# A change to a kernel

A Trainium2 kernel in raw Bass. Each change is traced through the code before it is run; then its result is given, and at the end why.

## The inputs

From the reference program:

~~~python
D_MODEL = 2048
BATCH = 1
SEQ = 128
DEPTH = 1
DEC_BATCH = 1
DEC_SEQ = 256
PAST_LEN = 128
GRID_W = 64
N_HEADS = 16
N_KV_HEADS = 4
HEAD_DIM = D_MODEL // N_HEADS
Q_WIDTH = N_HEADS * HEAD_DIM
KV_WIDTH = N_KV_HEADS * HEAD_DIM
HY_WIDTH = D_MODEL // 2
HY_SHORT_K = 3
HY_EMB_DIM = 33
HY_FILTER_HIDDEN = 64
HY_FAST_DECAY = 0.3
HY_SLOW_DECAY = 1.5
HY_DECAY_TARGET = 1e-2
N_BRANCH = 2
IN_WIDTH = Q_WIDTH + 2 * KV_WIDTH + 3 * HY_WIDTH + N_BRANCH * D_MODEL
N_EXPERTS = 16
EXPERT_FF = D_MODEL // 2
CAPACITY_FACTOR = 2
Q_BLOCK = 128
ROPE_THETA = 10000.0
NORM_EPS = 1e-6
kernel_name = 'hybrid_diffusion_attn_hyena_ec_step'
~~~

The reference program's inputs, by name, type and shape:

~~~text
x_prompt: float32 [1, 128, 2048]
x_sample: float32 [1, 256, 2048]
cache_k_ctx: float32 [1, 1, 128, 4, 128]
cache_v_ctx: float32 [1, 1, 128, 4, 128]
c: float32 [1, 2048]
c_ctx: float32 [2048]
w_ada: float32 [1, 2048, 12288]
b_ada: float32 [1, 12288]
g_pre_mix: float32 [1, 2048]
g_post_mix: float32 [1, 2048]
g_pre_ffn: float32 [1, 2048]
g_post_ffn: float32 [1, 2048]
w_in: float32 [1, 2048, 10240]
q_norm_g: float32 [1, 128]
k_norm_g: float32 [1, 128]
w_attn_o: float32 [1, 2048, 2048]
hy_conv_w: float32 [1, 3, 3072]
hy_conv_b: float32 [1, 3072]
hy_f1_w: float32 [1, 33, 64]
hy_f1_b: float32 [1, 64]
hy_sin_freq: float32 [1, 64]
hy_f2_w: float32 [1, 64, 64]
hy_f2_b: float32 [1, 64]
hy_f3_w: float32 [1, 64, 2048]
hy_skip: float32 [1, 1024]
w_hy_o: float32 [1, 1024, 2048]
w_out: float32 [1, 2048, 2048]
w_router: float32 [1, 2048, 16]
w_exp_gate: float32 [1, 16, 2048, 1024]
w_exp_up: float32 [1, 16, 2048, 1024]
w_exp_down: float32 [1, 16, 1024, 2048]
~~~

## The kernel

This version passes the check below. Parts that the changes do not touch are left out, as marked.

~~~python
from contextlib import ExitStack
import math
import numpy as np
import concourse.bass as bass
from concourse import mybir
F32 = mybir.dt.float32
ALU = mybir.AluOpType
ACT = mybir.ActivationFunctionType
AX_X = mybir.AxisListType.X
ds = bass.ds
P = 128
D = 2048
KT = D // P
NC_ = 512
HK = 8
TC, TL = 128, 256
T = TC + TL
MT = T // P
SEG = ((0, TC), (TC, T))
NH, NKV, HD = 16, 4, 128
GRP = NH // NKV
KVW = NKV * HD
HYW = D // 2
HYT = HYW // P
PAST = 128
NE = 16
FF = D // 2
CAPC, CAPL = 2 * TC // NE, 2 * TL // NE
SLOTS = CAPC + CAPL
EPS = 1e-6
SCALE = HD ** -0.5
HF = 64
HE = 33
MAGIC = 1.5 * 2.0 ** 23
TWO_PI = 2.0 * math.pi
PI_A = 6.28125
PI_B = float(np.float32(np.round((TWO_PI - PI_A) * 2 ** 20) / 2 ** 20))
PI_C = float(np.float32(TWO_PI - PI_A - PI_B))
PI_IN = 3.1415925
ADA_A = 8
SHIFT1, SCALE1, GATE1, SHIFT2, SCALE2, GATE2 = range(6)
C_COND, C_BADA, C_GPRE1, C_GPOST1, C_GPRE2, C_GPOST2, C_CW, C_CB, C_SKIP = 0, 32, 128, 144, 160, 176, 192, 264, 288
N_COLS = 296
T_ID, T_SEL2, T_SEL16, T_SLOT = 0, 128, 130, 146
N_TABS = 178
def build(nc, x_prompt, x_sample, cache_k, cache_v, cols, w_ada, w_in, qk_g, w_attn_o, f1_w, f_vec, f2_w,
# ... lines 47 to 49 left out
    with ctx:
        def sb(name, n):
            return ctx.enter_context(nc.sbuf_tensor(name, [P, n], F32))
        def sem(name):
            return ctx.enter_context(nc.semaphore(name))
        def view(t, off, *dims):
            n = int(np.prod(dims))
            v = t[:, off:off + n]
            if len(dims) == 1:
                return v
            names = "abcd"[:len(dims)]
            return v.rearrange(f"p ({' '.join(names)}) -> p {' '.join(names)}",
                               **{k: d for k, d in zip(names[1:], dims[1:])})
        ring_t = sb("ring", 4 * HK * NC_)
        RA, RB, RC = sb("RA", MT * D), sb("RB", MT * D), sb("RC", MT * D)
        RE, RF, RG = sb("RE", 2 * MT * D), sb("RF", 3072), sb("RG", 2048)
        KC = sb("KC", N_COLS + N_TABS)
        MODS = sb("MODS", 192 + 64 + 64)
        SM = sb("SM", 136)
        ring = view(ring_t, 0, 4, HK, NC_)
        col = KC[:, 0:N_COLS]
        ident = KC[:, N_COLS + T_ID:N_COLS + T_ID + P]
# ... lines 72 to 82 left out
        q_st = view(RA, 0, MT, GRP, HD)
        k_st = view(RA, 1536, 4, HD)
        v_st = view(RA, 2048, 4, HD)
        qT = view(RA, 2560, GRP, T)
        kT = view(RA, 4096, NC_)
        res = view(RA, 0, MT, D)
        hT = view(RB, 0, KT, T)
        scat = view(RB, 0, NE, T)
        xn = view(RC, 0, MT, D)
        Z = view(RC, 0, 3, 2, NC_)
# ... lines 93 to 95 left out
        oT = view(RC, 0, NH, T)
        mix = view(RC, 0, MT, D)
        facc = view(RC, 0, MT, D)
# ... lines 99 to 107 left out
        qkN = view(RE, 0, MT, D + KVW)
        vN = view(RE, 7680, 4, KVW)
        kcN = view(RE, 9728, KVW)
        prob = view(RE, 10240, 2, 2 * 384 + TC)
        sg = view(RE, 0, 2 * KT, T)
        xeT = view(RE, 0, KT, NE, SLOTS)
# ... lines 114 to 117 left out
        x_cur = view(RF, 0, KT, SLOTS)
        s_cur = view(RF, 768, T)
        hTe = view(RF, 1152, HK, SLOTS)
# ... lines 121 to 124 left out
        probT = view(RG, 1024, 896)
# ... lines 126 to 131 left out
        act_s, h_s = view(RG, 0, NC_), view(RG, 512, NC_)
        ye = view(RG, 1024, 2, NC_)
# ... lines 134 to 137 left out
        mx = view(SM, 36, 2, 3)
        nb = view(SM, 42, 2, 3)
        rs = view(SM, 48, 2, 3)
        ri = view(SM, 54, 2, 3)
# ... lines 142 to 145 left out
        PS = ctx.enter_context(nc.psum_tensor("PS", [P, 8, 512], F32))
        def bank(b, n=512, off=0, p0=0, p1=P):
            return PS[p0:p1, b, off:off + n]
        landed = [sem(f"landed{j}") for j in range(4)]
        blocks_used = sem("blocks_used")
        small_in, x_in, filt_in, dft_in, qk_in, cache_in, xres_in, wr_in = (
            sem(n) for n in ("small_in", "x_in", "filt_in", "dft_in", "qk_in", "cache_in", "xres_in", "wr_in"))
# ... lines 153 to 161 left out
        qkv_raw, q_ms, q_rstd, qk_done, v_done, rope_done = (
            sem(n) for n in ("qkv_raw", "q_ms", "q_rstd", "qk_done", "v_done", "rope_done"))
        staged, at_trq, at_qT, at_kT, at_s, at_max, at_exp, at_norm, at_trp, at_pa, at_pb, at_o, at_oc = (
            sem(n) for n in ("staged", "at_trq", "at_qT", "at_kT", "at_s", "at_max", "at_exp", "at_norm",
# ... lines 166 to 177 left out
        facc_zero, xe_st, sc_st, e_silu, e_h, e_htr, e_hT, e_yc, e_sc, e_acc = (
            sem(n) for n in ("facc_zero", "xe_st", "sc_st", "e_silu", "e_h", "e_htr", "e_hT", "e_yc", "e_sc",
                             "e_acc"))
        sumsq4, ms4, rstd4, diag2_ready, g2_bc, g2_used, y_ready = (
            sem(n) for n in ("sumsq4", "ms4", "rstd4", "diag2_ready", "g2_bc", "g2_used", "y_ready"))
        B_HY = ADA_A // 2
        B_QKV = B_HY + 6
        B_GA = B_QKV + 6
        B_GB = B_GA + 4
        B_AO = B_GB + 2
        B_HO = B_AO + 2
        B_WO = B_HO + 1
        B_EX = B_WO + 2
        def block(w, h, c):
            return w[h * HK * P:(h + 1) * HK * P, ds(c * NC_, NC_)].rearrange("(k p) n -> p k n", p=P)
        blk = ctx.enter_context(nc.Block())
        @blk.sync
        def _(sp):
            def turn(b, parts):
                for j, (w, h, c) in enumerate(parts):
                    if b is not None:
                        sp.wait_ge(blocks_used, b * 4 + (j - 3))
                    sp.dma_start(ring[:, j], block(w, h, c)).then_inc(landed[j], 16)
            turn(None, [(w_ada, 0, 0), (w_ada, 1, 0), (w_ada, 0, 1), (w_ada, 1, 1)])
            with sp.Fori(1, ADA_A // 2) as i:
                turn(i, [(w_ada, 0, 2 * i), (w_ada, 1, 2 * i), (w_ada, 0, 2 * i + 1), (w_ada, 1, 2 * i + 1)])
            for base, ada0, in0, n in ((B_HY, 8, 6, 6), (B_QKV, 14, 0, 6), (B_GA, 20, 12, 4)):
                with sp.Fori(0, n) as i:
                    turn(i + base, [(w_ada, 0, i + ada0), (w_ada, 1, i + ada0),
                                    (w_in, 0, i + in0), (w_in, 1, i + in0)])
            for base, w, c0 in ((B_GB, w_in, 16), (B_AO, w_attn_o, 0)):
                with sp.Fori(0, 2) as i:
                    turn(i + base, [(w, 0, 2 * i + c0), (w, 1, 2 * i + c0),
                                    (w, 0, 2 * i + (c0 + 1)), (w, 1, 2 * i + (c0 + 1))])
            turn(B_HO, [(w_hy_o, 0, c) for c in range(4)])
            with sp.Fori(0, 2) as i:
                turn(i + B_WO, [(w_out, 0, 2 * i), (w_out, 1, 2 * i),
                                (w_out, 0, 2 * i + 1), (w_out, 1, 2 * i + 1)])
            with sp.Fori(0, NE) as e:
                def rows(w, n_rows, h, c):
                    return w[ds(e * n_rows + h * HK * P, HK * P), c * NC_:(c + 1) * NC_] \
                        .rearrange("(k p) n -> p k n", p=P)
                for n in range(2):
                    for j, (w, h) in enumerate(((w_gate, 0), (w_up, 0), (w_gate, 1), (w_up, 1))):
                        sp.wait_ge(blocks_used, e * 12 + (4 * (B_EX + n) + j - 3))
                        sp.dma_start(ring[:, j], rows(w, D, h, n)).then_inc(landed[j], 16)
                for j in range(4):
                    sp.wait_ge(blocks_used, e * 12 + (4 * (B_EX + 2) + j - 3))
                    sp.dma_start(ring[:, j], rows(w_down, FF, 0, j)).then_inc(landed[j], 16)
            for m in range(MT):
                sp.wait_ge(y_ready, m + 1)
                dst = y_prompt if m == 0 else y_sample[(m - 1) * P:m * P, :]
                sp.dma_start(dst, res[:, m, :]).then_inc(out_done, 16)
            sp.wait_ge(out_done, 16 * (MT + 2))
        @blk.tensor
        def _(pe):
            mm, trp = nc.tensor.matmul, nc.tensor.transpose
            def ada(b, j0, rows_bank):
                for h in range(2):
                    pe.wait_ge(landed[j0 + h], b * 16 + 16)
                    for k in range(HK):
                        kk, g = h * HK + k, k % 4
                        last = mm(bank(rows_bank, p0=32 * g, p1=32 * g + 32), condS[:, kk, :],
                                  ring[:, j0 + h, k, :], start=kk < 4, stop=kk >= KT - 4)
                    last.then_inc(blocks_used, 1)
            def ada_cols(c, which):
                pe.wait_ge(rows_copied, c + 1)
                src = rowbuf if which == 0 else tmp
                for j in range(4):
                    last = mm(PS[:, 6, ds(c * 8 + 2 * j, 2)], src[:, j * P:(j + 1) * P], sel2,
                              start=True, stop=True)
                last.then_inc(cols_done, 1)
            def channels(b, j0, b0, rhs):
                for h in range(2):
                    pe.wait_ge(landed[j0 + h], b * 16 + 16)
                    for k in range(HK):
                        for c in range(4):
                            last = mm(bank(b0 + c, T), ring[:, j0 + h, k, c * P:(c + 1) * P],
                                      rhs[:, h * HK + k, :], start=(h == 0 and k == 0),
                                      stop=(h == 1 and k == HK - 1))
                    last.then_inc(blocks_used, 1)
            def tokens(b, j0, b0, lhs):
                for h in range(2):
                    pe.wait_ge(landed[j0 + h], b * 16 + 16)
                    for k in range(HK):
                        for m in range(MT):
                            last = mm(bank(b0 + m), lhs[:, h * HK + k, m * P:(m + 1) * P],
                                      ring[:, j0 + h, k, :], start=(h == 0 and k == 0),
                                      stop=(h == 1 and k == HK - 1))
                    last.then_inc(blocks_used, 1)
# ... lines 268 to 362 left out
            def scores(g, j):
                b0 = 2 * (j % 2)
                mm(bank(b0, 384), qT[:, j, TC:TC + P], kT[:, TC:], start=True, stop=True)
                mm(bank(b0, TC, 384), qT[:, j, 0:TC], kT[:, 0:TC], start=True, stop=True)
                mm(bank(b0 + 1, 384), qT[:, j, TC + P:T], kT[:, TC:], start=True, stop=True).then_inc(at_s, 1)
            with pe.Fori(0, NKV) as g:
                pe.wait_ge(staged, g + 1)
                for j in range(GRP):
                    for m in range(MT):
                        last = trp(bank(j, P, m * P), q_st[:, m, j, :], ident)
                    last.then_inc(at_trq, 1)
                for m in range(4):
                    last = trp(bank(4, P, m * P), k_st[:, m, :], ident)
                last.then_inc(at_trq, 1)
                pe.wait_ge(at_qT, g * 4 + 4)
                pe.wait_ge(at_kT, g + 1)
                scores(g, 0)
                for j in range(GRP):
                    if j + 1 < GRP:
                        if j >= 1:
                            pe.wait_ge(at_exp, g * 4 + j)
                        scores(g, j + 1)
                    pe.wait_ge(at_norm, g * 4 + (j + 1))
                    for kt in range(3):
                        for qt in range(2):
                            o = kt * 256 + qt * P
                            last = trp(bank(4 + o // 512, P, o % 512),
                                       prob[:, j % 2, qt * 384 + kt * P:qt * 384 + (kt + 1) * P], ident)
                    last = trp(bank(5, P, 256), prob[:, j % 2, 768:896], ident)
                    last.then_inc(at_trp, 1)
                    pe.wait_ge(at_pa, g * 4 + (j + 1))
                    pe.wait_ge(at_pb, g * 4 + (j + 1))
                    b = 6 + j % 2
                    if j >= 2:
                        pe.wait_ge(at_oc, g * 4 + (j - 1))
                    mm(bank(b, TC), v_st[:, 0, :], probT[:, 768:896], start=True, stop=True)
                    for kt in range(3):
                        last = mm(bank(b, TL, TC), v_st[:, 1 + kt, :], probT[:, kt * 256:(kt + 1) * 256],
                                  start=kt == 0, stop=kt == 2)
                    last.then_inc(at_o, 1)
                pe.wait_ge(at_oc, g * 4 + 4)
# ... lines 404 to 409 left out
            with pe.Fori(0, 2) as i:
                for a in range(2):
                    pe.wait_ge(gate_sig, i * 8 + (17 if a == 0 else 13))
                    channels(i + B_GB, 2 * a, 4 * a, hT)
            pe.wait_ge(gate_sig, 33)
# ... lines 415 to 433 left out
            def broadcast_gates(ready, done, used):
                for n in range(8):
                    pe.wait_ge(ready, n + 1)
                    if n >= 2:
                        pe.wait_ge(used, n - 1)
                    mm(bank(6 + n % 2), ones, diag[:, n % 2, :], start=True, stop=True).then_inc(done, 1)
# ... lines 440 to 489 left out
            pe.wait_ge(gat_ca, KT)
            pe.wait_ge(facc_zero, 1)
            with pe.Fori(0, NE) as e:
                pe.wait_ge(xe_st, e + 1)
                for n in range(2):
                    for h in range(2):
                        pe.wait_ge(landed[2 * h], e * 48 + 16 * (B_EX + n + 1))
                        pe.wait_ge(landed[2 * h + 1], e * 48 + 16 * (B_EX + n + 1))
                        for k in range(HK):
                            for u in range(2):
# ... lines 500 to 502 left out
                                if k == HK - 1:
                                    last.then_inc(blocks_used, 1)
                for n in range(2):
                    pe.wait_ge(e_h, e * 2 + (n + 1))
                    for j in range(4):
                        o, src, i_ = bank(3, SLOTS, (4 * n + j) * SLOTS), h_s[0:SLOTS, j * P:(j + 1) * P], \
                            ident[0:SLOTS, 0:SLOTS]
                        last = mm(o, src, i_, start=True, stop=True) if j == 0 else trp(o, src, i_)
                    last.then_inc(e_htr, 1)
                pe.wait_ge(e_hT, e + 1)
                for i in range(2):
                    pe.wait_ge(landed[2 * i], e * 48 + 16 * (B_EX + 3))
                    pe.wait_ge(landed[2 * i + 1], e * 48 + 16 * (B_EX + 3))
                    for k in range(HK):
                        for u in range(2):
                            last = mm(bank(2 + i, p0=64 * u, p1=64 * u + SLOTS), hTe[:, k, :],
                                      ring[:, 2 * i + u, k, :], start=k == 0, stop=k == HK - 1)
                            if k == HK - 1:
                                last.then_inc(blocks_used, 1)
                pe.wait_ge(sc_st, e + 1)
                for i in range(2):
                    pe.wait_ge(e_yc, e * 2 + (i + 1))
                    for m in range(MT):
                        for u in range(2):
                            n = (i * MT + m) * 2 + u
                            if n >= 4:
                                pe.wait_ge(e_acc, e * 12 + (n - 3))
                            mm(bank(4 + n % 4), s_cur[64 * u:64 * u + SLOTS, m * P:(m + 1) * P],
                               ye[64 * u:64 * u + SLOTS, i, :], start=True, stop=True).then_inc(e_sc, 1)
                pe.wait_ge(e_acc, e * 12 + 12)
            broadcast_gates(diag2_ready, g2_bc, g2_used)
        @blk.scalar
        def _(act):
            A = nc.scalar.activation
# ... lines 537 to 561 left out
            def rows(used, src_bank, dst):
                act.wait_ge(blocks_used, used)
                A(dst, bank(src_bank), ACT.Copy).then_inc(rows_copied, 1)
# ... lines 565 to 602 left out
            rows(4 * B_QKV + 22, 7, rowbuf)
            act.wait_ge(blocks_used, 4 * B_QKV + 24)
            for m in range(MT):
                A(vN[:, m, :], bank(m), ACT.Copy).then_inc(v_done, 1)
            act.wait_ge(v_done, MT)
            act.dma_start(state_v, vN[:, 0, :]).then_inc(out_done, 16)
            act.wait_ge(qk_done, 5)
            act.dma_start(state_k, qkN[:, 0, D:D + KVW]).then_inc(out_done, 16)
            with act.Fori(0, NKV) as g:
                for j in range(GRP):
                    act.wait_ge(at_trq, g * 5 + (j + 1))
                    A(qT[:, j, :], bank(j, T), ACT.Copy).then_inc(at_qT, 1)
                for j in range(GRP):
                    p = j % 2
                    act.wait_ge(at_max, g * 4 + (j + 1))
                    if j >= 2:
                        act.wait_ge(at_trp, g * 4 + (j - 1))
                    A(prob[:, p, 0:384], bank(2 * p, 384), ACT.Exp, bias=nb[:, p, 0:1], scale=SCALE,
                      accum_out=rs[:, p, 0:1])
                    A(prob[:, p, 384:768], bank(2 * p + 1, 384), ACT.Exp, bias=nb[:, p, 1:2], scale=SCALE,
                      accum_out=rs[:, p, 1:2])
                    A(prob[:, p, 768:896], bank(2 * p, TC, 384), ACT.Exp, bias=nb[:, p, 2:3], scale=SCALE,
                      accum_out=rs[:, p, 2:3])
                    act.drain()
                    act.nop().then_inc(at_exp, 1)
                    act.wait_ge(at_trp, g * 4 + (j + 1))
                    if j >= 1:
                        act.wait_ge(at_o, g * 4 + j)
                    A(probT[:, 0:512], bank(4), ACT.Copy).then_inc(at_pa, 1)
                    act.wait_ge(at_o, g * 4 + (j + 1))
                    A(oT[:, ds(g * 4 + j, 1), :], bank(6 + p, T), ACT.Copy).then_inc(at_oc, 1)
            act.wait_ge(at_oc, NH)
            act.dma_start(res[:, 0, :], x_prompt).then_inc(xres_in, 16)
            act.dma_start(res[:, 1:3, :], x_sample.rearrange("(m p) d -> p m d", p=P)).then_inc(xres_in, 16)
            act.wait_ge(out_done, 32)
            act.nop().then_inc(gate_sig, 1)
            with act.Fori(0, 4) as i:
                act.wait_ge(cols_done, i + 20)
                rows(i * 4 + (4 * B_GA + 2), 7, rowbuf)
                act.wait_ge(blocks_used, i * 4 + (4 * B_GA + 4))
                for j in range(4):
                    A(sg[:, ds(i * 4 + j, 1), :], bank(j, T), ACT.Sigmoid).then_inc(gate_sig, 1)
# ... lines 645 to 686 left out
            with act.Fori(0, NE) as e:
                for n in range(2):
                    act.wait_ge(blocks_used, e * 12 + (4 * (B_EX + n) + 4))
                    if n:
                        act.wait_ge(e_h, e * 2 + 1)
                    A(act_s[0:SLOTS, :], bank(n, p1=SLOTS), ACT.Silu).then_inc(e_silu, 1)
                for i in range(2):
                    act.wait_ge(blocks_used, e * 12 + (4 * (B_EX + 2) + 2 * i + 2))
                    for u in range(2):
                        last = A(ye[64 * u:64 * u + SLOTS, i, :], bank(2 + i, p0=64 * u, p1=64 * u + SLOTS),
                                 ACT.Copy)
                    last.then_inc(e_yc, 1)
            for m in range(MT):
                act.wait_ge(e_acc, 12 * NE)
                A(sq_scr, facc[:, m, :], ACT.Square, accum_out=ss[:, m:m + 1]).then_inc(sumsq4, 1)
                act.drain()
        @blk.gpsimd
        def _(pool):
            g_ = nc.gpsimd
            g_.memset(condS[:, :, :], 0.0).then_inc(cond_ready, 1)
            g_.memset(neghalf, -0.5)
            pool.drain()
            def inv_root(src_sem, n, cols_, done):
                pool.wait_ge(src_sem, n)
                g_.tensor_tensor(rstd[:, 0:cols_], ss[:, 0:cols_], neghalf[:, 0:cols_],
                                 ALU.pow).then_inc(done, 1)
            inv_root(ms1, 1, MT, rstd1)
            with pool.Fori(0, 5) as i:
                pool.wait_ge(q_ms, i + 1)
                g_.tensor_tensor(rstd, ss, neghalf, ALU.pow).then_inc(q_rstd, 1)
            pool.wait_ge(qk_done, 5)
            pool.wait_ge(v_done, MT)
            pool.wait_ge(cache_in, 32)
            with pool.Fori(0, NKV) as g:
                g_.tensor_copy(q_st[:, :, :, :].rearrange("p m j d -> p m (j d)"), qkN[:, :, ds(g * 512, 512)])
                g_.tensor_copy(k_st[:, 0:3, :], qkN[:, :, ds(g * HD + D, HD)])
                g_.tensor_copy(k_st[:, 3, :], kcN[:, ds(g * HD, HD)])
                g_.tensor_copy(v_st[:, :, :], vN[:, :, ds(g * HD, HD)])
                pool.drain()
                g_.memset(SM[:, 120:121], 0.0).then_inc(staged, 1)
                pool.wait_ge(at_o, g * 4 + 4)
            inv_root(ms2, 1, MT, rstd2)
            pool.wait_ge(mod3_read, 1)
            g_.memset(wr[:, :, :], 0.0)
            g_.memset(ones, 1.0).then_inc(wr_zero, 1)
            pool.wait_ge(wr_zero, 1)
            pool.dma_start(wr[:, :, 0:NE], w_router.rearrange("(k p) e -> p k e", p=P)).then_inc(wr_in, 16)
            inv_root(ms3, 1, MT, rstd3s)
            pool.wait_ge(gat_lv, KT)
            pool.wait_ge(gat_ca, KT)
            g_.memset(facc[:, :, :], 0.0).then_inc(facc_zero, 1)
            pool.wait_ge(sg_cp, 12)
            with pool.Fori(0, NE) as e:
                g_.tensor_copy(x_cur[:, :, :], xeT[:, :, ds(e, 1), :].rearrange("p k o s -> p k (o s)"))\
                    .then_inc(xe_st, 1)
                g_.tensor_copy(s_cur, scat[:, ds(e, 1), :].rearrange("p o t -> p (o t)")).then_inc(sc_st, 1)
                pool.wait_ge(e_sc, e * 12 + 12)
            g_.memset(ones, 1.0).then_inc(wr_zero, 1)
            inv_root(ms4, 1, MT, rstd4)
        @blk.vector
        def _(dve):
            V = nc.vector
            ts_, tt, stt = V.tensor_scalar, V.tensor_tensor, V.scalar_tensor_tensor
            def mean_square(sem_in, n_in, cols_, width, done):
                dve.wait_ge(sem_in, n_in)
                ts_(ss[:, 0:cols_], ss[:, 0:cols_], 1.0 / width, EPS, ALU.mult, ALU.add).then_inc(done, 1)
# ... lines 753 to 790 left out
            def read_mods(lo, hi, n):
                dve.wait_ge(cols_done, n)
                tt(mod[:, lo:hi, :], PS[:, 6, 2 * lo:2 * hi].rearrange("p (a c) -> p a c", c=2),
                   col[:, C_BADA + lo:C_BADA + hi].unsqueeze(2).to_broadcast([P, hi - lo, 2]), ALU.add)
                dve.drain()
            def gains(dst, part, gain, add):
                stt(out=dst, in0=mod[:, part * KT:(part + 1) * KT, :], scalar=add,
                    in1=col[:, gain:gain + KT].unsqueeze(2).to_broadcast([P, KT, 2]), op0=ALU.add, op1=ALU.mult)
# ... lines 799 to 900 left out
            dve.drain()
            V.memset(SM[:, 121:122], 0.0).then_inc(mod2_read, 1)
            with dve.Fori(0, NKV) as g:
                dve.wait_ge(at_trq, g * 5 + 5)
                V.tensor_copy(kT, bank(4)).then_inc(at_kT, 1)
                def maxima(j):
                    p = j % 2
                    dve.wait_ge(at_s, g * 4 + (j + 1))
                    V.reduce_max(mx[:, p, 0:1], bank(2 * p, 384), AX_X)
                    V.reduce_max(mx[:, p, 1:2], bank(2 * p + 1, 384), AX_X)
                    V.reduce_max(mx[:, p, 2:3], bank(2 * p, TC, 384), AX_X)
                    dve.drain()
                    ts_(nb[:, p, :], mx[:, p, :], -SCALE, None, ALU.mult).then_inc(at_max, 1)
                    dve.drain()
                maxima(0)
                for j in range(GRP):
                    p = j % 2
                    if j + 1 < GRP:
                        maxima(j + 1)
                    dve.wait_ge(at_exp, g * 4 + (j + 1))
                    V.reciprocal(ri[:, p, :], rs[:, p, :])
                    dve.drain()
                    for t, (lo, hi) in enumerate(((0, 384), (384, 768), (768, 896))):
                        last = ts_(prob[:, p, lo:hi], prob[:, p, lo:hi], ri[:, p, t:t + 1], None, ALU.mult)
                    last.then_inc(at_norm, 1)
                    dve.wait_ge(at_trp, g * 4 + (j + 1))
                    if j >= 1:
                        dve.wait_ge(at_o, g * 4 + j)
                    V.tensor_copy(probT[:, 512:896], bank(5, 384)).then_inc(at_pb, 1)
                dve.drain()
            read_mods(80, 96, 24)
            gains(gout[:, 1], GATE2, C_GPOST2, 0.0)
            dve.drain()
            V.memset(SM[:, 121:122], 0.0).then_inc(mod3_read, 1)
            dve.wait_ge(gate_sig, 33)
            V.memset(SM[:, 122:123], 0.0).then_inc(ao_done, 1)
            with dve.Fori(0, 2) as i:
                for a in range(2):
# ... lines 939 to 969 left out
            def diagonals(which, n, ready):
                c, q = n // 4, n % 4
                for j in range(4):
                    last = ts_(diag[:, n % 2, j * P:(j + 1) * P], ident,
                               gout[:, which, 4 * q + j, c:c + 1], None, ALU.mult)
                last.then_inc(ready, 1)
# ... lines 976 to 992 left out
            def over_experts(v):
                return v.unsqueeze(2).to_broadcast([P, MT, NE])
# ... lines 995 to 1030 left out
            def gated(m):
                s, o, n = (selC[:, :, :], CAPL, CAPC) if m == 0 else (selL[:, m - 1, :, :], 0, CAPL)
                for u in range(2):
                    last = tt(selG[:, :, 64 * u + o:64 * u + o + n], s,
                              aff[:, m, :].unsqueeze(2).to_broadcast([P, NE, n]), ALU.mult)
                last.then_inc(sg_ready, 1)
# ... lines 1037 to 1041 left out
            for m in (1, 2):
# ... lines 1043 to 1047 left out
                gated(m)
            dve.wait_ge(facc_zero, 1)
            dve.wait_ge(sg_cp, 12)
            with dve.Fori(0, NE) as e:
                for n in range(2):
                    dve.wait_ge(e_silu, e * 2 + (n + 1))
                    if n:
                        dve.wait_ge(e_htr, e * 2 + 1)
                    tt(h_s[0:SLOTS, :], act_s[0:SLOTS, :], bank(n, p0=64, p1=64 + SLOTS),
                       ALU.mult).then_inc(e_h, 1)
                dve.wait_ge(e_htr, e * 2 + 2)
                V.tensor_copy(hTe[:, :, :], bank(3, HK * SLOTS).rearrange("p (k s) -> p k s", k=HK))\
                    .then_inc(e_hT, 1)
                for i in range(2):
                    for m in range(MT):
                        for u in range(2):
                            n = (i * MT + m) * 2 + u
                            q = slice((2 * i + u) * NC_, (2 * i + u + 1) * NC_)
                            dve.wait_ge(e_sc, e * 12 + (n + 1))
                            tt(facc[:, m, q], facc[:, m, q], bank(4 + n % 4), ALU.add).then_inc(e_acc, 1)
                dve.drain()
# ... lines 1069 to 1080 left out
    def dft(L):
        ang = np.pi * (2 * np.arange(L)[None, :] + 1) * np.arange(L)[:, None] / (2 * L)
        return np.cos(ang), np.sin(ang)
# ... lines 1084 to 1091 left out
    def positions(L):
        t = np.linspace(0.0, 1.0, L, dtype=f32)
        bands = (HE - 1) // 2
        w = (f32(TWO_PI) * np.arange(L, dtype=f32) / f32(L)).astype(f32)
        f = np.linspace(1e-4, bands - 1, bands, dtype=f32)
        ang = (w[:, None] * f[None, :]).astype(f32)
        z = np.concatenate([t[:, None], np.cos(ang), -np.sin(ang)], axis=-1).astype(f32)
        lo, hi = math.log(1e-2) / 1.5, math.log(1e-2) / 0.3
        deltas = np.abs(np.linspace(lo, hi, HYW, dtype=f32))
        return z, np.exp(-t[:, None] * deltas[None, :]).astype(f32)
# ... lines 1102 to 1115 left out
def kernel(**inputs):
# ... lines 1117 to 1119 left out
    def columns(v):
        return np.asarray(v).reshape(-1, P).T
# ... lines 1122 to 1141 left out
    for name, v in ins:
        arrays[f"in_{name}"] = np.ascontiguousarray(v)
        args.append(nc.dram_tensor(f"in_{name}", v.shape, F32, kind="ExternalInput").ap())
    for name, shape in outs:
        args.append(nc.dram_tensor(f"out_{name}", shape, F32, kind="ExternalOutput").ap())
# ... lines 1147 to 1151 left out
~~~

## The check

Each version is built for the chip and then run in the instruction-level simulator with its race detector on. The run must end, and the outputs must be finite and agree with the reference within bounds. A version can fail by a data race, a semaphore race, a deadlock, NaN or inf, wrong values, a read of memory that it has not written, or a refusal by the build. The simulator fills memory that was never written with NaN and refuses most reads of bytes that still belong to an earlier tile.

## Change 1, to the kernel above

~~~diff
--- before.py
+++ after.py
@@ -80,11 +80,10 @@
         rot = view(RA, 512, 2, 2, 2, HD)
         gain_b = view(RA, 1536, 2, HD)
         t_a, t_b = view(RA, 1792, NC_), view(RA, 2304, NC_)
-        q_st = view(RA, 0, MT, GRP, HD)
-        k_st = view(RA, 1536, 4, HD)
-        v_st = view(RA, 2048, 4, HD)
-        qT = view(RA, 2560, GRP, T)
-        kT = view(RA, 4096, NC_)
+        kT = view(RA, 0, NKV, T + PAST)
+        q_st = view(RA, 2048, 2, MT, HD)
+        qT = view(RA, 2816, 2, T)
+        v_st = view(RA, 3584, 4, HD)
         res = view(RA, 0, MT, D)
         hT = view(RB, 0, KT, T)
         scat = view(RB, 0, NE, T)
@@ -129,7 +128,7 @@
         lgr = view(RG, 512, T)
         selC = view(RG, 512, NE, CAPC)
         aT, wk, cum = view(RG, 896, T), view(RG, 1280, T), view(RG, 1664, T)
-        act_s, h_s = view(RG, 0, NC_), view(RG, 512, NC_)
+        act_s, h_s = view(RF, 1536, NC_), view(RG, 0, 2, NC_)
         ye = view(RG, 1024, 2, NC_)
         ss = view(SM, 0, 12)
         neghalf = view(SM, 124, 12)
@@ -161,8 +160,8 @@
             sem(n) for n in ("u_ready", "u_tr", "u_cp", "u_dft", "z_ready", "z_inv", "yh_done"))
         qkv_raw, q_ms, q_rstd, qk_done, v_done, rope_done = (
             sem(n) for n in ("qkv_raw", "q_ms", "q_rstd", "qk_done", "v_done", "rope_done"))
-        staged, at_trq, at_qT, at_kT, at_s, at_max, at_exp, at_norm, at_trp, at_pa, at_pb, at_o, at_oc = (
-            sem(n) for n in ("staged", "at_trq", "at_qT", "at_kT", "at_s", "at_max", "at_exp", "at_norm",
+        q_staged, v_staged, at_trk, at_kT, at_trq, at_qT, at_s, at_max, at_exp, at_norm, at_trp, at_pa, at_pb, at_o, at_oc = (
+            sem(n) for n in ("q_staged", "v_staged", "at_trk", "at_kT", "at_trq", "at_qT", "at_s", "at_max", "at_exp", "at_norm",
                              "at_trp", "at_pa", "at_pb", "at_o", "at_oc"))
         mod2_read, gate_sig, ao_done, ho_done, mod3_read = (
             sem(n) for n in ("mod2_read", "gate_sig", "ao_done", "ho_done", "mod3_read"))
@@ -360,47 +359,59 @@
                 tokens(i + B_QKV, 2, 0, hT)
                 ada_cols(i + 14, 0)
             pe.wait_ge(mod2_read, 1)
-            def scores(g, j):
-                b0 = 2 * (j % 2)
-                mm(bank(b0, 384), qT[:, j, TC:TC + P], kT[:, TC:], start=True, stop=True)
-                mm(bank(b0, TC, 384), qT[:, j, 0:TC], kT[:, 0:TC], start=True, stop=True)
-                mm(bank(b0 + 1, 384), qT[:, j, TC + P:T], kT[:, TC:], start=True, stop=True).then_inc(at_s, 1)
-            with pe.Fori(0, NKV) as g:
-                pe.wait_ge(staged, g + 1)
+            pe.wait_ge(cache_in, 32)
+            pe.wait_ge(v_done, MT)
+            for g in range(NKV):
+                for m in range(4):
+                    src = kcN[:, g * HD:(g + 1) * HD] if m == 3 else qkN[:, m, D + g * HD:D + (g + 1) * HD]
+                    last = trp(bank(g, P, m * P), src, ident)
+                last.then_inc(at_trk, 1)
+            def queries(h, j):
+                pe.wait_ge(q_staged, h + 1)
+                for m in range(MT):
+                    last = trp(bank(6, P, m * P), q_st[:, j % 2, m, :], ident)
+                last.then_inc(at_trq, 1)
+            def scores(h, g, j):
+                b0, p = 2 * (j % 2), j % 2
+                keys = kT[:, ds(g, 1), :].rearrange("p o t -> p (o t)")
+                pe.wait_ge(at_qT, h + 1)
+                mm(bank(b0, 384), qT[:, p, TC:TC + P], keys[:, TC:], start=True, stop=True)
+                mm(bank(b0, TC, 384), qT[:, p, 0:TC], keys[:, 0:TC], start=True, stop=True)
+                mm(bank(b0 + 1, 384), qT[:, p, TC + P:T], keys[:, TC:], start=True, stop=True).then_inc(at_s, 1)
+            def step(g, j, more):
+                h = g * 4 + j
+                pe.wait_ge(at_norm, h + 1)
+                for kt in range(3):
+                    for qt in range(2):
+                        o = kt * 256 + qt * P
+                        trp(bank(4 + o // 512, P, o % 512),
+                            prob[:, j % 2, qt * 384 + kt * P:qt * 384 + (kt + 1) * P], ident)
+                trp(bank(5, P, 256), prob[:, j % 2, 768:896], ident).then_inc(at_trp, 1)
+                if more or j + 2 < GRP:
+                    scores(h + 2, g + (j + 2) // GRP, j)
+                if j == 0:
+                    pe.wait_ge(v_staged, g + 1)
+                pe.wait_ge(at_pa, h + 1)
+                pe.wait_ge(at_pb, h + 1)
+                mm(bank(7, TC), v_st[:, 0, :], probT[:, 768:896], start=True, stop=True)
+                for kt in range(3):
+                    last = mm(bank(7, TL, TC), v_st[:, 1 + kt, :], probT[:, kt * 256:(kt + 1) * 256],
+                              start=kt == 0, stop=kt == 2)
+                last.then_inc(at_o, 1)
+                if more or j + 3 < GRP:
+                    queries(h + 3, j + 3)
+            queries(0, 0)
+            pe.wait_ge(at_kT, NKV)
+            scores(0, 0, 0)
+            queries(1, 1)
+            scores(1, 0, 1)
+            queries(2, 2)
+            with pe.Fori(0, NKV - 1) as g:
                 for j in range(GRP):
-                    for m in range(MT):
-                        last = trp(bank(j, P, m * P), q_st[:, m, j, :], ident)
-                    last.then_inc(at_trq, 1)
-                for m in range(4):
-                    last = trp(bank(4, P, m * P), k_st[:, m, :], ident)
-                last.then_inc(at_trq, 1)
-                pe.wait_ge(at_qT, g * 4 + 4)
-                pe.wait_ge(at_kT, g + 1)
-                scores(g, 0)
-                for j in range(GRP):
-                    if j + 1 < GRP:
-                        if j >= 1:
-                            pe.wait_ge(at_exp, g * 4 + j)
-                        scores(g, j + 1)
-                    pe.wait_ge(at_norm, g * 4 + (j + 1))
-                    for kt in range(3):
-                        for qt in range(2):
-                            o = kt * 256 + qt * P
-                            last = trp(bank(4 + o // 512, P, o % 512),
-                                       prob[:, j % 2, qt * 384 + kt * P:qt * 384 + (kt + 1) * P], ident)
-                    last = trp(bank(5, P, 256), prob[:, j % 2, 768:896], ident)
-                    last.then_inc(at_trp, 1)
-                    pe.wait_ge(at_pa, g * 4 + (j + 1))
-                    pe.wait_ge(at_pb, g * 4 + (j + 1))
-                    b = 6 + j % 2
-                    if j >= 2:
-                        pe.wait_ge(at_oc, g * 4 + (j - 1))
-                    mm(bank(b, TC), v_st[:, 0, :], probT[:, 768:896], start=True, stop=True)
-                    for kt in range(3):
-                        last = mm(bank(b, TL, TC), v_st[:, 1 + kt, :], probT[:, kt * 256:(kt + 1) * 256],
-                                  start=kt == 0, stop=kt == 2)
-                    last.then_inc(at_o, 1)
-                pe.wait_ge(at_oc, g * 4 + 4)
+                    step(g, j, True)
+            for j in range(GRP):
+                step(NKV - 1, j, False)
+            pe.wait_ge(at_oc, NH)
             with pe.Fori(0, 4) as i:
                 ada(i + B_GA, 0, 7)
                 pe.wait_ge(gate_sig, i * 4 + 1)
@@ -489,8 +500,18 @@
             pe.wait_ge(gat_lv, KT)
             pe.wait_ge(gat_ca, KT)
             pe.wait_ge(facc_zero, 1)
+            def scatter(base, i, m):
+                t = i * MT + m
+                if m == 0:
+                    pe.wait_ge(e_yc, base * 2 + (i + 1))
+                for u in range(2):
+                    n = 2 * t + u
+                    pe.wait_ge(e_acc, base * 12 + (n + 1))
+                    mm(bank(4 + n % 4), s_cur[64 * u:64 * u + SLOTS, m * P:(m + 1) * P],
+                       ye[64 * u:64 * u + SLOTS, i, :], start=True, stop=True).then_inc(e_sc, 1)
             with pe.Fori(0, NE) as e:
                 pe.wait_ge(xe_st, e + 1)
+                pe.wait_ge(sc_st, e + 1)
                 for n in range(2):
                     for h in range(2):
                         pe.wait_ge(landed[2 * h], e * 48 + 16 * (B_EX + n + 1))
@@ -502,34 +523,33 @@
                                           stop=(h == 1 and k == HK - 1))
                                 if k == HK - 1:
                                     last.then_inc(blocks_used, 1)
+                        t = 2 * n + h
+                        scatter(e, t // MT, t % MT)
                 for n in range(2):
+                    if n == 1:
+                        scatter(e, 1, 1)
+                        scatter(e, 1, 2)
                     pe.wait_ge(e_h, e * 2 + (n + 1))
                     for j in range(4):
-                        o, src, i_ = bank(3, SLOTS, (4 * n + j) * SLOTS), h_s[0:SLOTS, j * P:(j + 1) * P], \
+                        o, src, i_ = bank(2 + n, SLOTS, j * SLOTS), h_s[0:SLOTS, n, j * P:(j + 1) * P], \
                             ident[0:SLOTS, 0:SLOTS]
                         last = mm(o, src, i_, start=True, stop=True) if j == 0 else trp(o, src, i_)
                     last.then_inc(e_htr, 1)
-                pe.wait_ge(e_hT, e + 1)
+                pe.wait_ge(e_hT, e * 2 + 1)
                 for i in range(2):
                     pe.wait_ge(landed[2 * i], e * 48 + 16 * (B_EX + 3))
                     pe.wait_ge(landed[2 * i + 1], e * 48 + 16 * (B_EX + 3))
                     for k in range(HK):
+                        if i == 0 and k == HK // 2:
+                            pe.wait_ge(e_hT, e * 2 + 2)
                         for u in range(2):
                             last = mm(bank(2 + i, p0=64 * u, p1=64 * u + SLOTS), hTe[:, k, :],
                                       ring[:, 2 * i + u, k, :], start=k == 0, stop=k == HK - 1)
                             if k == HK - 1:
                                 last.then_inc(blocks_used, 1)
-                pe.wait_ge(sc_st, e + 1)
-                for i in range(2):
-                    pe.wait_ge(e_yc, e * 2 + (i + 1))
-                    for m in range(MT):
-                        for u in range(2):
-                            n = (i * MT + m) * 2 + u
-                            if n >= 4:
-                                pe.wait_ge(e_acc, e * 12 + (n - 3))
-                            mm(bank(4 + n % 4), s_cur[64 * u:64 * u + SLOTS, m * P:(m + 1) * P],
-                               ye[64 * u:64 * u + SLOTS, i, :], start=True, stop=True).then_inc(e_sc, 1)
-                pe.wait_ge(e_acc, e * 12 + 12)
+            pe.wait_ge(sc_st, NE + 1)
+            for t in range(2 * MT):
+                scatter(NE, t // MT, t % MT)
             broadcast_gates(diag2_ready, g2_bc, g2_used)
         @blk.scalar
         def _(act):
@@ -608,29 +628,40 @@
             act.dma_start(state_v, vN[:, 0, :]).then_inc(out_done, 16)
             act.wait_ge(qk_done, 5)
             act.dma_start(state_k, qkN[:, 0, D:D + KVW]).then_inc(out_done, 16)
-            with act.Fori(0, NKV) as g:
+            for g in range(0, NKV, 2):
+                act.wait_ge(at_trk, g + 1)
+                A(kT[:, g, :], bank(g), ACT.Copy).then_inc(at_kT, 1)
+            def queries(h, j):
+                act.wait_ge(at_trq, h + 1)
+                A(qT[:, j % 2, :], bank(6, T), ACT.Copy).then_inc(at_qT, 1)
+            def exponentials(h, j):
+                p = j % 2
+                act.wait_ge(at_max, h + 1)
+                for t, (lo, hi) in enumerate(((0, 384), (384, 768), (768, 896))):
+                    src = (bank(2 * p, 384), bank(2 * p + 1, 384), bank(2 * p, TC, 384))[t]
+                    A(prob[:, p, lo:hi], src, ACT.Exp, bias=nb[:, p, t:t + 1], scale=SCALE,
+                      accum_out=rs[:, p, t:t + 1])
+                act.drain()
+                act.nop().then_inc(at_exp, 1)
+            def step(g, j, more):
+                h = g * 4 + j
+                act.wait_ge(at_trp, h + 1)
+                A(probT[:, 0:512], bank(4), ACT.Copy).then_inc(at_pa, 1)
+                if more or j + 1 < GRP:
+                    exponentials(h + 1, j + 1)
+                act.wait_ge(at_o, h + 1)
+                A(oT[:, ds(h, 1), :], bank(7, T), ACT.Copy).then_inc(at_oc, 1)
+                if more or j + 3 < GRP:
+                    queries(h + 3, j + 3)
+            queries(0, 0)
+            queries(1, 1)
+            exponentials(0, 0)
+            queries(2, 2)
+            with act.Fori(0, NKV - 1) as g:
                 for j in range(GRP):
-                    act.wait_ge(at_trq, g * 5 + (j + 1))
-                    A(qT[:, j, :], bank(j, T), ACT.Copy).then_inc(at_qT, 1)
-                for j in range(GRP):
-                    p = j % 2
-                    act.wait_ge(at_max, g * 4 + (j + 1))
-                    if j >= 2:
-                        act.wait_ge(at_trp, g * 4 + (j - 1))
-                    A(prob[:, p, 0:384], bank(2 * p, 384), ACT.Exp, bias=nb[:, p, 0:1], scale=SCALE,
-                      accum_out=rs[:, p, 0:1])
-                    A(prob[:, p, 384:768], bank(2 * p + 1, 384), ACT.Exp, bias=nb[:, p, 1:2], scale=SCALE,
-                      accum_out=rs[:, p, 1:2])
-                    A(prob[:, p, 768:896], bank(2 * p, TC, 384), ACT.Exp, bias=nb[:, p, 2:3], scale=SCALE,
-                      accum_out=rs[:, p, 2:3])
-                    act.drain()
-                    act.nop().then_inc(at_exp, 1)
-                    act.wait_ge(at_trp, g * 4 + (j + 1))
-                    if j >= 1:
-                        act.wait_ge(at_o, g * 4 + j)
-                    A(probT[:, 0:512], bank(4), ACT.Copy).then_inc(at_pa, 1)
-                    act.wait_ge(at_o, g * 4 + (j + 1))
-                    A(oT[:, ds(g * 4 + j, 1), :], bank(6 + p, T), ACT.Copy).then_inc(at_oc, 1)
+                    step(g, j, True)
+            for j in range(GRP):
+                step(NKV - 1, j, False)
             act.wait_ge(at_oc, NH)
             act.dma_start(res[:, 0, :], x_prompt).then_inc(xres_in, 16)
             act.dma_start(res[:, 1:3, :], x_sample.rearrange("(m p) d -> p m d", p=P)).then_inc(xres_in, 16)
@@ -697,7 +728,7 @@
                                  ACT.Copy)
                     last.then_inc(e_yc, 1)
             for m in range(MT):
-                act.wait_ge(e_acc, 12 * NE)
+                act.wait_ge(e_acc, 12 * NE + 16)
                 A(sq_scr, facc[:, m, :], ACT.Square, accum_out=ss[:, m:m + 1]).then_inc(sumsq4, 1)
                 act.drain()
         @blk.gpsimd
@@ -717,14 +748,24 @@
             pool.wait_ge(qk_done, 5)
             pool.wait_ge(v_done, MT)
             pool.wait_ge(cache_in, 32)
-            with pool.Fori(0, NKV) as g:
-                g_.tensor_copy(q_st[:, :, :, :].rearrange("p m j d -> p m (j d)"), qkN[:, :, ds(g * 512, 512)])
-                g_.tensor_copy(k_st[:, 0:3, :], qkN[:, :, ds(g * HD + D, HD)])
-                g_.tensor_copy(k_st[:, 3, :], kcN[:, ds(g * HD, HD)])
-                g_.tensor_copy(v_st[:, :, :], vN[:, :, ds(g * HD, HD)])
-                pool.drain()
-                g_.memset(SM[:, 120:121], 0.0).then_inc(staged, 1)
-                pool.wait_ge(at_o, g * 4 + 4)
+            def queries(h, j, wait=True):
+                if wait:
+                    pool.wait_ge(at_trq, h - 1)
+                g_.tensor_copy(q_st[:, j % 2, :, :], qkN[:, :, ds(h * HD, HD)]).then_inc(q_staged, 1)
+            def values(g, wait=True):
+                if wait:
+                    pool.wait_ge(at_o, g * 4)
+                g_.tensor_copy(v_st[:, :, :], vN[:, :, ds(g * HD, HD)]).then_inc(v_staged, 1)
+            for h in range(GRP):
+                queries(h, h, h >= 2)
+            values(0, False)
+            for j in range(GRP):
+                queries(4 + j, j)
+            with pool.Fori(1, NKV - 1) as g:
+                values(g)
+                for j in range(GRP):
+                    queries(g * 4 + (4 + j), j)
+            values(NKV - 1)
             inv_root(ms2, 1, MT, rstd2)
             pool.wait_ge(mod3_read, 1)
             g_.memset(wr[:, :, :], 0.0)
@@ -734,13 +775,23 @@
             inv_root(ms3, 1, MT, rstd3s)
             pool.wait_ge(gat_lv, KT)
             pool.wait_ge(gat_ca, KT)
-            g_.memset(facc[:, :, :], 0.0).then_inc(facc_zero, 1)
+            g_.memset(facc[:, :, :], 0.0)
             pool.wait_ge(sg_cp, 12)
-            with pool.Fori(0, NE) as e:
-                g_.tensor_copy(x_cur[:, :, :], xeT[:, :, ds(e, 1), :].rearrange("p k o s -> p k (o s)"))\
+            g_.memset(s_cur, 0.0).then_inc(facc_zero, 1)
+            g_.memset(ye[:, :, :], 0.0).then_inc(e_yc, 2)
+            pool.wait_ge(facc_zero, 1)
+            g_.memset(SM[:, 120:121], 0.0).then_inc(sc_st, 1)
+            g_.tensor_copy(x_cur[:, :, :], xeT[:, :, 0:1, :].rearrange("p k o s -> p k (o s)")).then_inc(xe_st, 1)
+            def scatter_matrix(e):
+                pool.wait_ge(e_sc, e * 12 + 12)
+                g_.tensor_copy(s_cur, scat[:, ds(e, 1), :].rearrange("p o t -> p (o t)")).then_inc(sc_st, 1)
+            with pool.Fori(0, NE - 1) as e:
+                scatter_matrix(e)
+                pool.wait_ge(blocks_used, e * 12 + (4 * (B_EX + 2)))
+                g_.tensor_copy(x_cur[:, :, :], xeT[:, :, ds(e + 1, 1), :].rearrange("p k o s -> p k (o s)"))\
                     .then_inc(xe_st, 1)
-                g_.tensor_copy(s_cur, scat[:, ds(e, 1), :].rearrange("p o t -> p (o t)")).then_inc(sc_st, 1)
-                pool.wait_ge(e_sc, e * 12 + 12)
+            scatter_matrix(NE - 1)
+            pool.wait_ge(e_htr, 2 * NE)
             g_.memset(ones, 1.0).then_inc(wr_zero, 1)
             inv_root(ms4, 1, MT, rstd4)
         @blk.vector
@@ -900,34 +951,41 @@
             gains(gout[:, 0], GATE1, C_GPOST1, 0.0)
             dve.drain()
             V.memset(SM[:, 121:122], 0.0).then_inc(mod2_read, 1)
-            with dve.Fori(0, NKV) as g:
-                dve.wait_ge(at_trq, g * 5 + 5)
-                V.tensor_copy(kT, bank(4)).then_inc(at_kT, 1)
-                def maxima(j):
-                    p = j % 2
-                    dve.wait_ge(at_s, g * 4 + (j + 1))
-                    V.reduce_max(mx[:, p, 0:1], bank(2 * p, 384), AX_X)
-                    V.reduce_max(mx[:, p, 1:2], bank(2 * p + 1, 384), AX_X)
-                    V.reduce_max(mx[:, p, 2:3], bank(2 * p, TC, 384), AX_X)
-                    dve.drain()
-                    ts_(nb[:, p, :], mx[:, p, :], -SCALE, None, ALU.mult).then_inc(at_max, 1)
-                    dve.drain()
-                maxima(0)
+            for g in range(1, NKV, 2):
+                dve.wait_ge(at_trk, g + 1)
+                V.tensor_copy(kT[:, g, :], bank(g)).then_inc(at_kT, 1)
+            def maxima(h, j):
+                p = j % 2
+                dve.wait_ge(at_s, h + 1)
+                V.reduce_max(mx[:, p, 0:1], bank(2 * p, 384), AX_X)
+                V.reduce_max(mx[:, p, 1:2], bank(2 * p + 1, 384), AX_X)
+                V.reduce_max(mx[:, p, 2:3], bank(2 * p, TC, 384), AX_X)
+                dve.drain()
+                ts_(nb[:, p, :], mx[:, p, :], -SCALE, None, ALU.mult).then_inc(at_max, 1)
+            def normalise(h, j):
+                p = j % 2
+                dve.wait_ge(at_exp, h + 1)
+                V.reciprocal(ri[:, p, :], rs[:, p, :])
+                dve.drain()
+                for t, (lo, hi) in enumerate(((0, 384), (384, 768), (768, 896))):
+                    last = ts_(prob[:, p, lo:hi], prob[:, p, lo:hi], ri[:, p, t:t + 1], None, ALU.mult)
+                last.then_inc(at_norm, 1)
+            def step(g, j, more):
+                h = g * 4 + j
+                dve.wait_ge(at_trp, h + 1)
+                V.tensor_copy(probT[:, 512:896], bank(5, 384)).then_inc(at_pb, 1)
+                if more or j + 2 < GRP:
+                    maxima(h + 2, j)
+                if more or j + 1 < GRP:
+                    normalise(h + 1, j + 1)
+            maxima(0, 0)
+            maxima(1, 1)
+            normalise(0, 0)
+            with dve.Fori(0, NKV - 1) as g:
                 for j in range(GRP):
-                    p = j % 2
-                    if j + 1 < GRP:
-                        maxima(j + 1)
-                    dve.wait_ge(at_exp, g * 4 + (j + 1))
-                    V.reciprocal(ri[:, p, :], rs[:, p, :])
-                    dve.drain()
-                    for t, (lo, hi) in enumerate(((0, 384), (384, 768), (768, 896))):
-                        last = ts_(prob[:, p, lo:hi], prob[:, p, lo:hi], ri[:, p, t:t + 1], None, ALU.mult)
-                    last.then_inc(at_norm, 1)
-                    dve.wait_ge(at_trp, g * 4 + (j + 1))
-                    if j >= 1:
-                        dve.wait_ge(at_o, g * 4 + j)
-                    V.tensor_copy(probT[:, 512:896], bank(5, 384)).then_inc(at_pb, 1)
-                dve.drain()
+                    step(g, j, True)
+            for j in range(GRP):
+                step(NKV - 1, j, False)
             read_mods(80, 96, 24)
             gains(gout[:, 1], GATE2, C_GPOST2, 0.0)
             dve.drain()
@@ -1048,24 +1106,33 @@
                 gated(m)
             dve.wait_ge(facc_zero, 1)
             dve.wait_ge(sg_cp, 12)
+            V.memset(SM[:, 121:122], 0.0).then_inc(e_acc, 4)
+            def accumulate(turn, i, m):
+                for u in range(2):
+                    n = (i * MT + m) * 2 + u
+                    q = slice((2 * i + u) * NC_, (2 * i + u + 1) * NC_)
+                    dve.wait_ge(e_sc, turn * 12 + (n + 1))
+                    tt(facc[:, m, q], facc[:, m, q], bank(4 + n % 4), ALU.add).then_inc(e_acc, 1)
+            def products(e, n):
+                dve.wait_ge(e_silu, e * 2 + (n + 1))
+                tt(h_s[0:SLOTS, n, :], act_s[0:SLOTS, :], bank(n, p0=64, p1=64 + SLOTS), ALU.mult).then_inc(e_h, 1)
+            def products_to_columns(e, n):
+                dve.wait_ge(e_htr, e * 2 + (n + 1))
+                V.tensor_copy(hTe[:, 4 * n:4 * n + 4, :],
+                              bank(2 + n, 4 * SLOTS).rearrange("p (k s) -> p k s", k=4)).then_inc(e_hT, 1)
             with dve.Fori(0, NE) as e:
-                for n in range(2):
-                    dve.wait_ge(e_silu, e * 2 + (n + 1))
-                    if n:
-                        dve.wait_ge(e_htr, e * 2 + 1)
-                    tt(h_s[0:SLOTS, :], act_s[0:SLOTS, :], bank(n, p0=64, p1=64 + SLOTS),
-                       ALU.mult).then_inc(e_h, 1)
-                dve.wait_ge(e_htr, e * 2 + 2)
-                V.tensor_copy(hTe[:, :, :], bank(3, HK * SLOTS).rearrange("p (k s) -> p k s", k=HK))\
-                    .then_inc(e_hT, 1)
-                for i in range(2):
-                    for m in range(MT):
-                        for u in range(2):
-                            n = (i * MT + m) * 2 + u
-                            q = slice((2 * i + u) * NC_, (2 * i + u + 1) * NC_)
-                            dve.wait_ge(e_sc, e * 12 + (n + 1))
-                            tt(facc[:, m, q], facc[:, m, q], bank(4 + n % 4), ALU.add).then_inc(e_acc, 1)
-                dve.drain()
+                accumulate(e, 0, 0)
+                accumulate(e, 0, 1)
+                products(e, 0)
+                accumulate(e, 0, 2)
+                accumulate(e, 1, 0)
+                products(e, 1)
+                products_to_columns(e, 0)
+                accumulate(e, 1, 1)
+                accumulate(e, 1, 2)
+                products_to_columns(e, 1)
+            for t in range(2 * MT):
+                accumulate(NE, t // MT, t % MT)
             mean_square(sumsq4, MT, MT, D, ms4)
             dve.wait_ge(rstd4, 1)
             dve.wait_ge(wr_zero, 2)
~~~

### Trace

1. Hunks in order.
   - RA views: `kT` floats 0..2048, `q_st` 2048..2816, `qT` 2816..3584, `v_st` 3584..4096. `k_st` goes.
   - `act_s` moves to RF 1536..2048; `h_s` becomes two slots at RG 0..1024.
   - Semaphores: `q_staged`, `v_staged` and `at_trk` are new, `staged` goes.
   - PE attention: K transposed once for all groups (banks 0..3), Q per head (bank 6), outputs in bank 7, scores two heads ahead.
   - PE experts: scatter of the previous expert inside the current one; h transposes in banks 2 and 3.
   - ACT: half the kT copies, software-pipelined exponentials, final `e_acc` threshold 12*NE+16.
   - Pool: per-head staging, `s_cur`/`ye` zeroing, lagged `s_cur`.
   - DVE: other kT copies, pipelined maxima/normalise, 17 accumulation turns.

2. K setup. PE passes `mod2_read`, `cache_in` 32 and `v_done` 3 before writing banks 0..3, so ACT's `vN` reads of banks 0..2 are over. The old `staged` wait also carried `qk_done`. Is qkN final now? `mod2_read` is incremented by a DVE memset after all its earlier work and a drain. The norm and rope lines are left out; nothing printed lets ACT or Pool write qkN. `at_kT` receives 2 increments from ACT and 2 from DVE, and PE waits for all 4. Readers ACT (banks 0, 2) and DVE (banks 1, 3) never share a bank, and bank 0 is rewritten by scores only after `at_kT` 4. Key order 0, 1, 2, cache matches vN slots 0..3.

3. Q buffers. Pool: queries 0 and 1 free, query 2 waits `at_trq` 1, query 3 waits 2, then h waits h-1. Slot h%2 was last read by transpose h-2, whose count is h-1: exact. PE rewrites bank 6 for query h+3 only after `scores(h + 2, ...)` waited `at_qT` h+3. ACT then writes qT slot (h+3)%2, last read by scores h+1, which precedes `at_trq` h+4 on PE; matmuls complete in program order. The last queries(15) comes from step 12, under `j + 3 < GRP` with j=0. 16 queries are staged: 4 + 4 + 2*4.

4. Values. `values(1)` waits `at_o` 4 after queries(7), which needs `at_trq` 6, issued at the end of step 2. PE needs `v_staged` 2 in step 4, so no cycle. values(2): queries(11) needs `at_trq` 10, end of step 6; then `at_o` 8, end of step 7. values(3): queries(15) needs 14, end of step 10; then `at_o` 12. Each is available before steps 8 and 12.

5. Could the four engines lock? At step h: PE needs `at_norm` h+1; DVE gives it after maxima(h+1), which needs `at_s` h+2, sent by PE in step h-1 (preloaded for h=0). scores(h+2) needs `at_qT` h+3, made at the end of ACT step h-1. ACT's exponentials(h+1) need `at_max` h+2, done in DVE step h-1. ACT gives `at_pa` h+1 before blocking there. First trip: ACT queries 0, 1, exponentials 0, queries 2 match PE's prologue. Last trip h=15: no scores, no exponentials, only copy and output. All waits are met.

6. Reuse in attention. Banks 4/5: PE waited `at_pa`/`at_pb` of the previous head. Score banks 2p, 2p+1 are rewritten after `at_norm` h+1, behind `at_exp` and the maxima. DVE drops its `at_o` wait on probT: `at_trp` h+1 follows the previous output matmuls in PE completion order. ACT writes probT 0:512 after waiting `at_o` h. Bank 7 loses its `at_oc` wait: is the oT copy of h-1 finished? PE waits `at_pa` h+1, and that ACT copy follows the oT copy of h-1 on a strict FIFO engine. Covered. prob, rs and nb slots: exp(h+1) follows `at_trp` h+1, past the transposes and normalise of h-1; nb is rewritten by maxima(h+2) after `at_exp` h+1.

7. DVE drain after `ts_(nb...)` is gone. mx[p] is next written two heads later with drains between, ri likewise; reciprocal to scalar use keeps its drain. The Trainium skill warns that an unsynchronised same-engine read-after-write is unsafe (VectorE page); no such pair is exposed here.

8. Expert initialisation. `facc_zero` now comes after `sg_cp` 12. Does its producer wait on it? PE's wait stands after its selection work, with only the expert loop, the turn 16 scatters and `broadcast_gates` following; DVE waits both after `gated`. Parts of those regions are left out, and the printed parts show no cycle. `ye` zeros give `e_yc` 2, and the `SM[:, 120:121]` memset behind `pool.wait_ge(facc_zero, 1)` gives `sc_st` 1. Clearing `s_cur` and `ye` keeps stale values out of `facc` in turn 0. The increments of 2 and 4 are unlike the skill overview's "compute semaphores by 1", but no printed line shows the builder refusing them, and totals are consistent.

9. Scatter counts. Global index G writes bank 4+G%4 after `e_acc` ≥ G+1; after accumulation G-4 the count is 4+(G-4)+1=G+1. G=3 needs 4, preset. Total 4+17*12=208=12*NE+16, ACT's threshold. `e_yc`: turn e, half i needs 2e+i+1; expert e-1 half i brings 2+2(e-1)+i+1, equal. `sc_st`: turn e needs e+1, `scatter_matrix(e-1)` gives e+1; final 17=NE+1. `x_cur`: `blocks_used` 12e+4*B_EX+8 is exactly gate/up of e finished; `xe_st` ends at 16.

10. Expert ordering. PE: gu00,S0,gu01,S1,gu10,S2,gu11,S3,T0,S4,S5,T1,down. DVE: A0,A1,products0,A2,A3,products1,columns0,A4,A5,columns1. S2 needs A0, S3 needs A1, T0 needs products0 (silu0 needs gu01), S4 needs A2 and S5 needs A3. products1 needs gu11; columns0 needs T0; A4 needs S4; T1 needs products1. No cycle for e=0, a middle e, or 15; turn 16 runs S0..S5 against A0..A5.

11. Expert memory. T0 overwrites bank 2 after `e_yc` 2e+1 and T1 bank 3 after 2e+2, so ACT's old ye reads are done. Down i=0 writes bank 2 after columns0 (`e_hT` 2e+1); k=4 waits 2e+2, covering hTe 4..7 and bank 3. New ye is written after down, behind S5. h_s slot n is free since `e_htr` of e-1; act_s is guarded by `e_h` 2e+1 and, for the next expert, by PE's `e_h` 2e+2 before new gate/up. Gate/up bank n is likewise read before reuse. facc's removed drain: the same slice is 12 additions back, and the `e_sc`/`e_acc` chain proves G-4 finished.

12. `ones` is refilled after `e_sc` 192 and `e_htr` 32 while turn 16 still reads ye and s_cur. If `ones` lay in those bytes it would race, but its view is left out; the `e_htr` wait covers either h_s or act_s. RF 1536..2048 is taken after `sg_cp` 12 through `xe_st`; other RF views are left out. RF ends at 3072, so bounds hold. h_s stays in bytes act_s/h_s already used.

13. Weighing: every printed count, slot and bank closes. The riskiest new access is the bank 7 rewrite without `at_oc`, closed by `pe.wait_ge(at_pa, h + 1)` together with ACT's order. Remaining doubt sits in the unprinted `ones` view and the larger compute increments. The forecast is a pass.

Verdict before the run: it passes the check (chance of passing: 83 in 100).

### Result

The version passed the check.

## Why change 1 passed

A near version failed with a data race:

~~~text
PsumBankConflict: PSUM bank conflict (core 0): PE WRITE(PS) and the earlier Activation READ(PS) both use PSUM bank 0, partitions 0-31, and nothing orders them: the earlier instruction is Activation instruction #91 and engine PE is only synchronized with Activation instructions through #90.
Prior Instruction I-2761 : ACT Activation wait:S[blocks_used]>=64 out=[dt.float32@RE_set+7680:[[12288, 128], [1, 512]]] in=[dt.float32@PS_set:[[4096, 128], [1, 512]], 0, 1, 0] func=ActivationFunctionType.Copy  update:S[v_done]++1
[cut]
~~~

From that version to this one:

~~~diff
--- before.py
+++ after.py
@@ -361,4 +361,5 @@
             pe.wait_ge(mod2_read, 1)
             pe.wait_ge(cache_in, 32)
+            pe.wait_ge(v_done, MT)
             for g in range(NKV):
                 for m in range(4):
~~~

The easiest place to break is the start of attention. ACT copies the value projections out of banks 0, 1 and 2 with `A(vN[:, m, :], bank(m), ACT.Copy).then_inc(v_done, 1)`. PE now transposes all keys at once into `bank(g, P, m * P)`, banks 0 to 3.

In the old code PE passed `pe.wait_ge(staged, g + 1)` first, and Pool had waited for `v_done` before it staged. The change moves the key transposes ahead of any staged wait, since `queries(0, 0)` comes after them. `pe.wait_ge(v_done, MT)` restores the order directly: all 3 copies are complete before bank 0 is written.

The near version lacks exactly that line. Its message names a PE write and an ACT read on bank 0, partitions 0-31, with PE synchronized only through ACT instruction #90. The earlier instruction is #91, I-2761, which waits `blocks_used` >= 64, that is 4 * 10 + 24, and updates `v_done`: the m = 0 copy. The PE instruction is likely the first key transpose.

The deciding rule is in the message and the PSUM page of the Trainium skill: two engines on one bank and quadrant need an order. On a chip this could raise `PSUM_COLLISION` or overwrite values before they are copied (not run).

The trace in hindsight. The forecast was right. Step 2 decided the place that the near run tests: it named `v_done` 3 as what ends ACT's reads of banks 0..2 before the key transposes. Step 13 ranked the bank 7 rewrite as riskiest; its chain through `at_pa` holds. 

The recount agrees: 16 staged queries, 208 `e_acc` increments, `sc_st` 17 and 192 scatters before `ones` is refilled. Step 2 on qkN, step 8 on the selection code and step 12 on `ones` and the other RF views rested on left-out lines. The pass settles for the checker that these do not race or deadlock, and that the increments of 2 and 4 are accepted.

To carry over. When PE work is hoisted ahead of a staging semaphore, list what that semaphore carried indirectly. Check that PE still waits for every ACT copy out of the PSUM banks it now writes first.
